# A change to a kernel

A Trainium2 kernel in Tile. Each change is traced through the code before it is run; then its result is given, and at the end why.

## The inputs

From the reference program:

~~~python
D_MODEL = 4096
BATCH = 1
SEQ = 128
DEPTH = 1
DEC_BATCH = 1
DEC_SEQ = 256
PAST_LEN = 128
GRID_W = 64
MIX_WIDTH = D_MODEL
RET_DK = 256
RET_DV = 256
RET_HEADS = D_MODEL // 512
RET_WIDTH = RET_HEADS * RET_DV
GDN_DK = 128
GDN_DV = 128
GDN_HEADS = D_MODEL // 256
GDN_WIDTH = GDN_HEADS * GDN_DV
CONV_K = 5
CHUNK = 64
ROPE_BASE = 10000.0
EPS = 1e-6
PROJ_SIZES = (RET_HEADS * RET_DK, RET_HEADS * RET_DK, RET_WIDTH, RET_WIDTH,
              GDN_HEADS * GDN_DK * 2 + GDN_WIDTH, GDN_WIDTH,
              GDN_HEADS, GDN_HEADS, GDN_HEADS, GDN_HEADS)
PROJ_DIM = sum(PROJ_SIZES)
kernel_name = "hybrid_retention_gdn_diffusion_step"
_first_inputs = setup_inputs
_narrow_inputs = setup_inputs
~~~

The reference program's inputs, by name, type and shape:

~~~text
x_prompt: float32 [1, 128, 4096]
x_sample: float32 [1, 256, 4096]
state_ret_fwd: float32 [1, 1, 8, 256, 256]
state_ret_bwd: float32 [1, 1, 8, 256, 256]
state_gdn_fwd: float32 [1, 1, 16, 128, 128]
state_gdn_bwd: float32 [1, 1, 16, 128, 128]
c: float32 [1, 4096]
c_ctx: float32 [4096]
w_ada: float32 [1, 4096, 12288]
b_ada: float32 [1, 12288]
norm_w: float32 [1, 4096]
w_in: float32 [1, 4096, 16448]
ret_decay_fwd: float32 [1, 8]
ret_decay_bwd: float32 [1, 8]
conv_w: float32 [1, 5, 6144]
gdn_a_log_fwd: float32 [1, 16]
gdn_a_log_bwd: float32 [1, 16]
gdn_dt_bias_fwd: float32 [1, 16]
gdn_dt_bias_bwd: float32 [1, 16]
gdn_norm_w: float32 [1, 128]
w_out: float32 [1, 4096, 4096]
final_norm_w: float32 [4096]
~~~

## The kernel

This version passes the check below. Parts that the changes do not touch are left out, as marked.

~~~python
from contextlib import ExitStack
import concourse.bass as bass
import concourse.tile as tile
from concourse import mybir
from concourse._compat import with_exitstack
F32 = mybir.dt.float32
F32R = mybir.dt.float32r
AF = mybir.ActivationFunctionType
ALU = mybir.AluOpType
AX = mybir.AxisListType
PSUM = bass.MemoryType.PSUM
DRAM = bass.MemoryType.DRAM
D = 4096
NK = 32
T = 384
EPS = 1e-6
NEG = -1e30
C_ID, C_TF, C_TB, C_NF, C_NB, C_ONE, C_SEL = 0, 128, 256, 384, 512, 640, 768
C_N = 770
R_ROPE, R_D, R_T = 0, 512, 896
R_N = 902
SEGS = ((0, 128), (128, 384))
SIZES = (2, 2, 2, 2, 4, 4, 4, 4, 4, 4)
LENT = (9, 13, 17, 21)
FIRST = (0, 1, 2, 3) + LENT
STAGES = (tuple((g, 0, 2) for g in FIRST),
# ... lines 27 to 34 left out
TAIL = 8
ADA_RING = 5
RAW_LIVE = 8
SLOT = 1000.0
PRE = 5
RING = 5
RAW_RING = 4
PACE = 1.4
CG = 166e3
CR = 45e3
COST = {"gates": 35e3, "gdn": CG, "ret": CR}
FMIN = 0.5
FLOOR = 600.0
GATE = 1500
FMAX = 1.0
MARGIN = 1200.0
MIN_SLOT = 500.0
AHEAD = 5
LAST = 10
XLEAD = 4
LEAD = 3
WAIT1 = 5000
WAIT2 = 8000
@with_exitstack
def hybrid_step(ctx: ExitStack, tc: tile.TileContext, x_prompt, x_sample, state_ret_fwd, state_ret_bwd,
                state_gdn_fwd, state_gdn_bwd, c, c_ctx, w_ada, b_ada, norm_w, w_in, ret_decay_fwd,
                ret_decay_bwd, conv_w, gdn_a_log_fwd, gdn_a_log_bwd, gdn_dt_bias_fwd, gdn_dt_bias_bwd,
                gdn_norm_w, w_out, final_norm_w, consts, rconsts, y_prompt, y_sample, new_ret_fwd,
                new_ret_bwd, new_gdn_fwd, new_gdn_bwd):
    nc = tc.nc
    V, A, G, PE, SP = nc.vector, nc.scalar, nc.gpsimd, nc.tensor, nc.sync
    ctx.enter_context(tc.manual_schedule())
    x_unit = [x_prompt[0], x_sample[0, 0:128], x_sample[0, 128:256]]
    y_unit = [y_prompt[0], y_sample[0, 0:128], y_sample[0, 128:256]]
    w_ada, w_in, w_out = w_ada[0], w_in[0], w_out[0]
    s_ret = (state_ret_fwd[0, 0], state_ret_bwd[0, 0])
    s_gdn = (state_gdn_fwd[0, 0], state_gdn_bwd[0, 0])
    n_ret = (new_ret_fwd[0, 0], new_ret_bwd[0, 0])
    n_gdn = (new_gdn_fwd[0, 0], new_gdn_bwd[0, 0])
    const = ctx.enter_context(tc.tile_pool(name="const", bufs=1))
    upool = ctx.enter_context(tc.tile_pool(name="upool", bufs=1))
    wpool = ctx.enter_context(tc.tile_pool(name="wpool", bufs=2))
    dpool = ctx.enter_context(tc.tile_pool(name="dpool", bufs=1, space=DRAM))
    ps_main = ctx.enter_context(tc.tile_pool(name="ps_main", bufs=1, space=PSUM))
    uh, ul = [None] * (NK // 2), [None] * (NK // 2)
    def pair(part, m, dtype=F32R):
        return upool.tile([128, 2, T], dtype, tag=f"{part}{m}", name=f"{part}{m}")
    def high(k):
        return uh[k // 2][:, k % 2]
    def low(k):
        return ul[k // 2][:, k % 2]
    ident = const.tile([128, 128], F32, name="ident")
    half_c = const.tile([128, 2, 12], F32, name="half_c")
    mid_ctx = ExitStack()
    mid = mid_ctx.enter_context(tc.tile_pool(name="mid", bufs=1))
    rawp = mid_ctx.enter_context(tc.tile_pool(name="rawp", bufs=1))
    neg = mid.tile([128, 2, 128], F32, name="neg")
    cw = mid.tile([128, 240], F32, name="cw")
    gnw = mid.tile([128, 1], F32, name="gnw")
    cst = mid.tile([128, 2 * NK + 32], F32, name="cst")
    sel = mid.tile([128, 2], F32, name="sel")
    rcon = mid.tile([128, R_N], F32, name="rcon")
    gt_beta = mid.tile([128, 2, 16, 3], F32, name="gt_beta")
    gt_ngc = mid.tile([128, 2, 16, 3], F32, name="gt_ngc")
    gt_eg = mid.tile([128, 2, 16, 3], F32, name="gt_eg")
    gt_neg = mid.tile([128, 2, 16, 3], F32, name="gt_neg")
    gt_egt = mid.tile([128, 2, 16, 3], F32, name="gt_egt")
    gt_ket = mid.tile([128, 2, 16, 3], F32, name="gt_ket")
    lgam = mid.tile([128, 2, 8], F32, name="lgam")
    rq_dec = mid.tile([128, 2, 2, 8], F32, name="rq_dec")
    rk_dec = mid.tile([128, 2, 8], F32, name="rk_dec")
    G.memset(half_c[:, 0], -0.5)
    G.memset(half_c[:, 1], 0.5)
    def power(out, x, plus):
        n = 1
        for v in x.shape[1:]:
            n *= v
        e = half_c[:, plus, 0:n]
        if len(x.shape) == 3:
            e = e.rearrange("p (a b) -> p a b", a=x.shape[1])
        elif len(x.shape) == 4:
            e = e.rearrange("p (a b c) -> p a b c", a=x.shape[1], b=x.shape[2])
        G.tensor_tensor(out, x, e, op=ALU.pow)
    d_part = dpool.tile([32, 128, 4 * T], F32, name="d_part")
    d_gc = dpool.tile([96, 128], F32, name="d_gc")
    d_m = [dpool.tile([48, 1024], F32, name=f"d_m{i}") for i in range(2)]
    d_x = [dpool.tile([48, 1024], F32, name=f"d_x{i}") for i in range(2)]
    d_mix = [dpool.tile([128, T], F32, name=f"d_mix{i}") for i in range(NK)]
    d_gate = dpool.tile([2, D], F32, name="d_gate")
    bg_list = []
    urgent = []
    clock = {"next": 0.0, "now": 0.0}
    left, due = {}, {}
    def pace(tag, ns):
        base = -ns if ns and ns < 0 else (SLOT if ns is None else max(MIN_SLOT, PACE * ns))
        if tag[0] not in COST:
            return base
        left[tag] = left.get(tag, COST[tag[0]]) - base
        if ns and ns < 0:
            return base
        kind, p = tag
        rem, end = max(left[tag], base), tag
        if kind != "gdn" and p < 7:
            rem, end = rem + COST["gdn"], ("gdn", p + 1)
        return max(FLOOR, base * min(FMAX, max(FMIN, (due[end] - clock["now"] - MARGIN) / rem)))
    def bg_step():
        while urgent:
            try:
                return pace(("urgent", 0), next(urgent[0]))
            except StopIteration:
                urgent.pop(0)
        while bg_list:
            tag, job = bg_list[0]
            try:
                return pace(tag, next(job))
            except StopIteration:
                bg_list.pop(0)
        return SLOT
    def bg_drain(tag=None):
        while bg_list and (tag is None or any(t == tag for t, _ in bg_list)):
            bg_step()
    def slot(ns):
        clock["now"] += ns
        clock["next"] -= ns
        if clock["next"] <= 0:
            clock["next"] = max(clock["next"], -SLOT) + bg_step()
    def load_piece(src, chunks, k0, nk, ring=None):
        shape = [128, nk, len(chunks), chunks[0][1]]
        if ring:
            raw = ring(shape)
        else:
            raw = wpool.tile(shape, F32, tag="raw", name="raw", bufs=RAW_RING)
        for i, (c0, cn) in enumerate(chunks):
            SP.dma_start(out=raw[:, :, i, :],
                         in_=src[k0 * 128:(k0 + nk) * 128, c0:c0 + cn].rearrange("(k p) n -> p k n", p=128))
        return raw
    def split_tile(raw, shape, place=None):
        if place:
            h, lo = place
        else:
            h = wpool.tile(shape, F32R, tag="wh", name="wh", bufs=RING)
            lo = wpool.tile(shape, F32R, tag="wl", name="wl", bufs=RING)
        A.copy(h, raw)
        V.tensor_tensor(lo, raw, h.bitcast(F32), op=ALU.subtract)
        return h, lo
    class Gemm:
        slots = 1920.0
        def __init__(self, kind, src, chunks, ks, done, pre=None, rows=None):
            self.kind, self.src, self.chunks, self.done, self.pre = kind, src, chunks, done, pre
            self.ks = ks
            self.rows = rows or (lambda k: k)
            self.ps = self.ps_alloc = self.raw = None
            self.batch, self.lend = 2, None
            self.hold = []
            self.pieces = [(self, i) for i in range(len(ks))]
        def prepare(self, i):
            if i % 2 == 0:
                self.raw = load_piece(self.src, self.chunks, self.rows(self.ks[i]), min(2, len(self.ks) - i))
            return split_tile(self.raw[:, i % 2], [128, 2, 256], self.lend and self.lend(i))
        def compute(self, i, hl):
            if self.ps is None:
                if self.ps_alloc:
                    self.ps = [self.ps_alloc(n) for n in range(3)]
                else:
                    if self.kind == "T":
                        while urgent:
                            bg_step()
                    shape, m = ([128, T], 4) if self.kind == "T" else ([128, 512], 3)
                    self.ps = [ps_main.tile(shape, F32, tag=f"mm{n}", name=f"mm{n}") for n in range(m)]
            if self.pre and i + PRE >= len(self.ks):
                self.pre()
                self.pre = None
            self.hold.append((i, hl))
            end = len(self.ks) - 1
            if i < end and (i == 0 or i > end - self.batch):
                return 1 if self.lend and self.lend(i) else 0
            for n, ps in enumerate(self.ps):
                for m, (h, lo) in self.hold:
                    k = self.ks[m]
                    st, sp = m == 0, m == end
                    if self.kind == "T":
                        wh = h[:, n // 2, (n % 2) * 128:(n % 2) * 128 + 128]
                        wl = lo[:, n // 2, (n % 2) * 128:(n % 2) * 128 + 128]
                        PE.matmul(ps, wh, high(k), start=st, stop=False)
                        PE.matmul(ps, wh, low(k), start=False, stop=False)
                        PE.matmul(ps, wl, high(k), start=False, stop=sp)
                        slot(3 * 160)
                    else:
                        a, b = high(k)[:, n * 128:n * 128 + 128], low(k)[:, n * 128:n * 128 + 128]
                        PE.matmul(ps, a, h, start=st, stop=False)
                        PE.matmul(ps, a, lo, start=False, stop=False)
                        PE.matmul(ps, b, h, start=False, stop=sp)
                        slot(3 * 213)
                if i == end:
                    self.done(n, ps)
            n = len([m for m, _ in self.hold if m == i or not (self.lend and self.lend(m))])
            self.hold = []
            return n
    class Gates:
        slots = 0.0
        def __init__(self, done):
            self.done = done
            self.ps = None
            self.pieces = [(self, i) for i in range(0, NK, 8)]
        def prepare(self, i):
            raw = load_piece(w_in, [(16384, 64)], i, 8)
            return split_tile(raw[:, :, 0], [128, 8, 64])
        def compute(self, i, hl):
            h, lo = hl
            if self.ps is None:
                self.ps = ps_main.tile([64, T], F32, tag="mm3", name="gps")
            for j in range(8):
                k = i + j
                PE.matmul(self.ps, h[:, j], high(k), start=(k == 0), stop=False)
                PE.matmul(self.ps, h[:, j], low(k), start=False, stop=False)
                PE.matmul(self.ps, lo[:, j], high(k), start=False, stop=(k == NK - 1))
            if i + 8 == NK:
                self.done(self.ps)
            return 1
    class Ada:
        slots = 450.0
        def __init__(self, c0, width, ps_alloc, done, ring=None):
            self.c0, self.width, self.ps_alloc, self.done, self.ring = c0, width, ps_alloc, done, ring
            self.ps = None
            self.pieces = [(self, i) for i in range(0, width // 256 * NK, 4)]
        def prepare(self, i):
            return load_piece(w_ada, [(self.c0 + 256 * (i // NK), 256)], i % NK, 4, self.ring)
        def compute(self, i, raw):
            if self.ps is None:
                self.ps = self.ps_alloc()
            cs = slice(256 * (i // NK), 256 * (i // NK) + 256)
            for q in range(4):
                k = i % NK + q
                PE.matmul(self.ps[32 * q:32 * q + 32, cs], cst[:, 2 * k:2 * k + 32], raw[:, q, 0],
                          start=(k < 4), stop=(k >= NK - 4), tile_position=(0, 32 * q))
            slot(450)
            if i + 4 == self.width // 256 * NK:
                self.done(self.ps)
            return 1
    class Do:
        slots = 0.0
        def __init__(self, fn, wall=False):
            self.fn, self.wall = fn, wall
            self.pieces = [(self, 0)]
        def prepare(self, i):
            return None
        def compute(self, i, hl):
            self.fn()
            return 1
    dues = {}
    def run_pieces(pieces):
        t = 0.0
        for obj, i in pieces:
            if (id(obj), i) in dues:
                due[dues[id(obj), i]] = t
            t += obj.slots
        ready, nxt = {}, 0
        out = {"do": 0, "ada": 0, "w": 0}
        room = {"do": len(pieces), "ada": ADA_RING - 1, "w": RING - 1}
        kind = lambda o: "do" if isinstance(o, Do) else ("ada" if isinstance(o, Ada) and o.ring else "w")
        for idx, (obj, i) in enumerate(pieces):
            while nxt < len(pieces) and (nxt <= idx or not getattr(pieces[nxt - 1][0], "wall", False) and out[kind(pieces[nxt][0])] < room[kind(pieces[nxt][0])]):
                o, j = pieces[nxt]
                ready[nxt] = o.prepare(j)
                out[kind(o)] += 1
                nxt += 1
            out[kind(obj)] -= obj.compute(i, ready.pop(idx))
    st_ctx = ExitStack()
    st = st_ctx.enter_context(tc.tile_pool(name="st", bufs=1))
    ps_st = st_ctx.enter_context(tc.tile_pool(name="ps_st", bufs=2, space=PSUM))
    con = st.tile([128, C_N], F32, tag="spill", name="con", bufs=2)
    boot = st.tile([64, 4, 128], F32, tag="spill", name="boot", bufs=2)
    crow = boot[:, 0]
    SP.dma_start(out=con, in_=consts)
    SP.dma_start(out=crow[0:32], in_=c_ctx.rearrange("(k p) -> k p", p=128))
    SP.dma_start(out=crow[32:64], in_=c[0].rearrange("(k p) -> k p", p=128))
    V.tensor_copy(ident, con[:, C_ID:C_ID + 128])
    V.tensor_copy(neg.rearrange("p d s -> p (d s)"), con[:, C_NF:C_NF + 256])
    V.tensor_copy(sel, con[:, C_SEL:C_SEL + 2])
    def psb():
        return ps_st.tile([128, 512], F32, tag="s", name="s")
    ps = psb()
    PE.transpose(ps[:, 0:64], crow, ident[0:64, 0:64])
    G.memset(cst[:, 2 * NK:], 0.0)
    A.activation(cst[:, 0:2 * NK].rearrange("p (k b) -> p b k", b=2), ps[:, 0:64].rearrange("p (b k) -> p b k", b=2), AF.Silu)
    brow, nrow, grow = boot[:, 1], boot[0:32, 2], boot[0:1, 3]
    vrow = st.tile([120, 2, 128], F32, tag="u32", name="vrow", bufs=2)
    G.dma_start(out=brow, in_=b_ada[0, 0:2 * D].rearrange("(k p) -> k p", p=128))
    G.dma_start(out=nrow, in_=norm_w[0].rearrange("(k p) -> k p", p=128))
    G.dma_start(out=grow, in_=gdn_norm_w[0:1, :])
    for i in range(2):
        n0 = 120 * i
        G.dma_start(out=vrow[:, i], in_=conv_w[0].rearrange("t (n p) -> (t n) p", p=128)[n0:n0 + 120])
    bT = st.tile([128, 64], F32, name="bT")
    nT = st.tile([128, 32], F32, name="nT")
    ps = psb()
# ... lines 331 to 339 left out
    ring = lambda shape: st.tile(shape, F32, tag="adar", name="adar", bufs=ADA_RING)
    sx = st.tile([128, 3, NK // 2], F32, name="sx")
    ss = st.tile([128, 3], F32, name="ssx")
    rx = st.tile([128, 3], F32, name="rx")
    xs = [pair("uh", m, F32).rearrange("p k (n c) -> p k n c", n=3) for m in range(NK // 2)]
    def xload(m):
        for n in range(3):
            xv = xs[m][:, :, n]
            SP.dma_start(out=xv, in_=x_unit[n][:, 256 * m:256 * m + 256].rearrange("p (k c) -> p k c", c=128))
            junk = st.tile([128, 2, 128], F32, tag="u32" if n < 2 else "asb", name="junk", bufs=2)
            if n < 2:
                A.activation(junk, xv, AF.Square, accum_out=sx[:, n, m:m + 1])
            else:
                V.tensor_tensor(junk, xv, xv, op=ALU.mult)
                V.tensor_reduce(sx[:, n, m:m + 1], junk, axis=AX.XY, op=ALU.add)
    def xnorm():
        V.tensor_reduce(ss, sx, axis=AX.X, op=ALU.add)
        V.tensor_scalar(ss, ss, scalar1=1.0 / D, scalar2=EPS, op0=ALU.mult, op1=ALU.add)
        power(rx, ss, 0)
        xscale(0)
        G.dma_start(out=rcon, in_=rconsts)
    shT = st.tile([128, NK, 2], F32, name="shT")
    mT = st.tile([128, NK, 2], F32, name="mT")
    bounds = [sum(SIZES[:i]) for i in range(len(SIZES) + 1)]
    def ada_done(s, which):
        k0, nk = bounds[s], SIZES[s]
        def done(ps):
            sb = st.tile([128, 512], F32, tag="asb", name="asb", bufs=2)
            A.copy(sb[:, 0:128 * nk], ps[:, 0:128 * nk])
            bg_list.append((("u", s), fin(sb)))
            if which:
                bg_list.append((("u", s), uprep(s)))
        def fin(sb):
            yield 1000
            p2 = psb()
            for q in range(nk):
                PE.transpose(p2[:, 128 * q:128 * q + 128], sb[:, 128 * q:128 * q + 128], ident)
            yield
            p2v = p2[:, 0:128 * nk].rearrange("p (q g b) -> p q b g", g=4, b=32)[:, :, 0:2]
            bb = bT[:, 32 * which + k0:32 * which + k0 + nk].unsqueeze(2).to_broadcast([128, nk, 2])
            out = (mT if which else shT)[:, k0:k0 + nk]
            V.tensor_reduce(out, p2v, axis=AX.X, op=ALU.add)
            V.tensor_tensor(out, out, bb, op=ALU.add)
            if which:
                V.scalar_tensor_tensor(out=out, in0=out, scalar=1.0,
                                       in1=nT[:, k0:k0 + nk].unsqueeze(2).to_broadcast([128, nk, 2]),
                                       op0=ALU.add, op1=ALU.mult)
        return done
    def xscale(s):
        for m in range(bounds[s] // 2, bounds[s + 1] // 2):
            for n in range(3):
                V.tensor_scalar(xs[m][:, :, n], xs[m][:, :, n], scalar1=rx[:, n:n + 1], scalar2=None, op0=ALU.mult)
    def uprep(s):
        for m in range(bounds[s] // 2, bounds[s + 1] // 2):
# ... lines 394 to 401 left out
            for j, ps in enumerate(pk):
                k = 2 * m + j
                u32 = st.tile([128, T], F32, tag="u32", name="u32", bufs=2)
# ... lines 405 to 412 left out
    groups = []
# ... lines 414 to 421 left out
    live = []
    def new_raw(owner):
        while len(live) >= RAW_LIVE:
            bg_drain(live[0])
            assert live[0] != owner
            o = live[0]
            while live and live[0] == o:
                live.pop(0)
        live.append(owner)
        return rawp.tile([128, 768], F32, tag="raw", name="rawt", bufs=RAW_LIVE)
    def part_done(g, first, k1):
        if g >= 4 and g not in LENT:
            return (spill_done(g, groups[g][0]),)
        pre, done = sum_done(g, None if first else "sbuf", False)
        if g in LENT:
            def pre():
                if first:
                    kept[g] = [pair("ul", NK // 2 - 2 * LENT.index(g) - 1 - i, F32).rearrange("p k t -> p (k t)")
                               for i in range(2)]
            if k1 == max(b for st in STAGES for h, _, b in st if h == g):
                add = done
                def done(n, ps):
                    add(n, ps)
                    if n == (3 if groups[g][0] == "T" else 2):
                        for i in range(2):
                            G.dma_start(out=d_part[g][:, 768 * i:768 * i + 768], in_=kept[g][i])
        return done, pre
    def sum_done(g, partial, last):
        kind, own, rt = groups[g][0], owner(g), rts[g // 2]
        def pre():
            if partial != "sbuf":
                kept[g] = [new_raw(own) for _ in range(2)]
            if partial == "dram":
                for i in range(2):
                    G.dma_start(out=kept[g][i], in_=d_part[g][:, 768 * i:768 * i + 768])
        def done(n, ps):
            box = kept[g]
            if kind == "T":
                t = box[n // 2][:, T * (n % 2):T * (n % 2) + T]
                if partial:
                    V.tensor_tensor(t, ps, t, op=ALU.add)
                else:
                    A.copy(t, ps)
            else:
                for i in range(2):
                    t = box[i][:, 256 * n:256 * n + 256]
                    if partial:
                        V.tensor_tensor(t, ps[:, 256 * i:256 * i + 256], t, op=ALU.add)
                    else:
                        (A.copy if i else V.tensor_copy)(t, ps[:, 256 * i:256 * i + 256])
            if last and n == (3 if kind == "T" else 2):
                for i, nm in enumerate("vz" if g % 2 else ("qk" if own[0] == "ret" else "kq")):
                    rt[nm] = box[i]
                if g % 2 == 0:
                    bg_list.append((own, gdn(own[1], rt) if own[0] == "gdn" else ret(own[1], rt)))
        return pre, done
    def spill_done(g, kind):
        box = {}
        def done(n, ps):
            if n == 0:
                box["t"] = st.tile([128, 4 * T], F32, tag="spill", name="spill", bufs=2)
            t = box["t"]
            if kind == "T":
                (A.copy if n % 2 else V.tensor_copy)(t[:, T * n:T * n + T], ps)
            else:
                for i in range(2):
                    o = 768 * i + 256 * n
                    (A.copy if i else V.tensor_copy)(t[:, o:o + 256], ps[:, 256 * i:256 * i + 256])
            if n == (3 if kind == "T" else 2):
                G.dma_start(out=d_part[g], in_=t)
        return done
    def interleave(a, b):
        out = []
        ia = ib = 0
        while ia < len(a) or ib < len(b):
            if ib >= len(b) or (ia < len(a) and ia * len(b) <= ib * len(a)):
                out.append(a[ia])
                ia += 1
            else:
                out.append(b[ib])
                ib += 1
        return out
    def ada_units(ada):
        return [ada[i:i + 2] for i in range(0, len(ada), 2)]
    def flat(units):
        return [p for u in units for p in (u if isinstance(u, list) else [u])]
    def ada_pieces(s):
        ps = [Ada(128 * bounds[s] + D * w, 128 * SIZES[s], lambda: ps_st.tile([128, 512], F32, tag="ada", name="ada"),
                  ada_done(s, w), ring) for w in range(2)]
        return ps[0].pieces + ps[1].pieces
# ... lines 512 to 515 left out
    pieces = xl[:XLEAD] + interleave(ada_pieces(0), xl[XLEAD:])
    ahead = ada_pieces(1)
    reached = {}
    for s, segs in enumerate(STAGES):
        gp = []
        for g, k0, k1 in segs:
# ... lines 522 to 530 left out
    def bank():
        return ps_bg.tile([128, 512], F32, tag="bg", name="bg")
    def conv(dst, x, ct):
        w = lambda t: cw[:, 48 * t + ct:48 * t + ct + 1]
        A.activation(dst, x, AF.Copy, scale=w(2))
        for t in (0, 1, 3, 4):
            o = t - 2
            for a, b in SEGS:
                lo, hi = max(a, a - o), min(b, b - o)
                V.scalar_tensor_tensor(out=dst[:, lo:hi], in0=x[:, lo + o:hi + o], scalar=w(t),
                                       in1=dst[:, lo:hi], op0=ALU.mult, op1=ALU.add)
            yield 650
    def softplus(x, y, s, ac):
        V.tensor_scalar(y, x, scalar1=-1.0, scalar2=None, op0=ALU.mult)
        V.tensor_tensor(y, y, x, op=ALU.min)
        A.activation(y, y, AF.Exp)
        yield 500
        V.tensor_scalar(s, y, scalar1=2.0, scalar2=None, op0=ALU.add)
        V.reciprocal(s, s)
        yield 1200
        V.tensor_tensor(s, s, y, op=ALU.mult)
        V.tensor_tensor(y, s, s, op=ALU.mult)
        V.tensor_scalar(ac, y, scalar1=2.0 / 17.0, scalar2=2.0 / 15.0, op0=ALU.mult, op1=ALU.add)
# ... lines 554 to 558 left out
        V.tensor_tensor(ac, ac, s, op=ALU.mult)
        V.tensor_scalar(x, x, scalar1=0.0, scalar2=None, op0=ALU.max)
        V.tensor_tensor(x, x, ac, op=ALU.add)
        yield 900
    def gates(graw):
        sh = [128, 2, 16, 3]
        gall = mx.tile([128, 4, 96], F32, tag="S", name="gall", bufs=2)
        ga, t1, t2, t3 = (gall[:, i].rearrange("p (d h n) -> p d h n", d=2, h=16) for i in range(4))
        con = mx.tile([128, 3, 128], F32, tag="acc", name="con2", bufs=2)
        par = mx.tile([128, 5, 16], F32, tag="d15", name="par", bufs=2)
        G.dma_start(out=con[:, 0:2], in_=consts[:, C_TF:C_TF + 256].rearrange("p (a b) -> p a b", a=2))
        G.dma_start(out=con[:, 2], in_=consts[:, C_ONE:C_ONE + 128])
# ... lines 571 to 577 left out
        ps = bank()
# ... lines 579 to 585 left out
        V.tensor_scalar(alog, alog, scalar1=-1.0, scalar2=None, op0=ALU.mult)
        yield
        yield from softplus(ga, t1, t2, t3)
        V.tensor_tensor(ga, ga, alog.unsqueeze(3).to_broadcast(sh), op=ALU.mult)
        yield
        yield
        ps = bank()
# ... lines 593 to 600 left out
        V.tensor_scalar(fl(gt_ngc), gc, scalar1=-1.0, scalar2=None, op0=ALU.mult)
# ... lines 602 to 605 left out
        V.tensor_scalar(fl(gt_neg), fl(gt_eg), scalar1=-1.0, scalar2=None, op0=ALU.mult)
        yield 1500
        ps = bank()
        PE.transpose(ps[0:96, 0:128], gc, ident)
        yield
        gT = mx.tile([96, 128], F32, tag="d15", name="gT", bufs=2)
        V.tensor_copy(gT, ps[0:96, 0:128])
        G.dma_start(out=d_gc, in_=gT)
        yield
        V.tensor_scalar(lgam, rdec, scalar1=-1.0, scalar2=None, op0=ALU.mult)
        r1, r2, r3 = (gall[:, i, 0:16].rearrange("p (d h) -> p d h", d=2) for i in (1, 2, 3))
        yield from softplus(lgam, r1, r2, r3)
        V.tensor_scalar(lgam, lgam, scalar1=-1.0, scalar2=None, op0=ALU.mult)
# ... lines 619 to 627 left out
        V.tensor_scalar(rq_dec, rq_dec, scalar1=1.0 / 16.0, scalar2=None, op0=ALU.mult)
    def u3(ap):
        return ap.rearrange("p (n t) -> p n t", n=3)
    def gdn(p, rt):
# ... lines 632 to 636 left out
        S = []
        for i, h in enumerate(heads):
            t = mx.tile([128, 2, T], F32, tag="gr", name="gr", bufs=2)
            G.dma_start(out=t, in_=d_gc.rearrange("(d h n) t -> h d (n t)", d=2, h=16)[h].partition_broadcast(128))
            gr.append(t)
            t = mx.tile([128, 2, 2, 128], F32, tag="S", name="S", bufs=2)
# ... lines 643 to 645 left out
        for x, base in ((kT, 16), (qT, 0)):
            acc = [mx.tile([128, T], F32, tag="acc", name="acc", bufs=2) for _ in range(2)]
# ... lines 648 to 653 left out
        ss = mx.tile([128, 2, 2, 3], F32, tag="ss", name="ss")
        rs = mx.tile([128, 2, 2, 3], F32, tag="rs", name="rs")
        nk = mx.tile([128, 2, 3], F32, tag="nk", name="nk")
        r2 = mx.tile([128, 2, 3], F32, tag="r2", name="r2")
        nb = mx.tile([128, 2, 2, 3], F32, tag="nb", name="nb")
        br = mx.tile([128, 2, 2, 3], F32, tag="br", name="br")
        kts = mx.tile([128, 2, 2, 3], F32, tag="kts", name="kts")
        cq = mx.tile([128, 2, 3], F32, tag="cq", name="cq")
# ... lines 662 to 676 left out
        V.tensor_scalar(ss, ss, scalar1=EPS, scalar2=None, op0=ALU.add)
# ... lines 678 to 689 left out
        for i in range(2):
            t = mx.tile([128, 4, 128], F32, tag="kt", name="kt", bufs=2)
# ... lines 692 to 699 left out
        U = mx.tile([128, 2, 6, 128], F32, tag="U", name="U")
# ... lines 701 to 721 left out
        dd = mx.tile([128, 12, 32], F32, tag="d15", name="dd", bufs=2)
# ... lines 723 to 732 left out
        M = mx.tile([128, 32, 32], F32, tag="M", name="M")
        G.dma_start(out=M[0:48].rearrange("p i j -> p (i j)"), in_=dm)
        yield
        tmp = mx.tile([128, 1024], F32, tag="tmp", name="tmp")
# ... lines 737 to 744 left out
        G.dma_start(out=dx, in_=M[0:48].rearrange("p i j -> p (i j)"))
# ... lines 746 to 771 left out
        P1 = mx.tile([128, 6, 32], F32, tag="d15", name="P1", bufs=2)
# ... lines 773 to 804 left out
        P2 = mx.tile([128, 6, 64], F32, tag="d15", name="P2", bufs=2)
# ... lines 806 to 822 left out
        acc = [mx.tile([128, T], F32, tag="acc", name="acc", bufs=2) for _ in range(2)]
# ... lines 824 to 841 left out
        wk = [mx.tile([128, 8, 128], F32, tag=tg, name="wk") for tg in ("M", "tmp")]
# ... lines 843 to 905 left out
        for i, h in enumerate(heads):
            o = mx.tile([128, 3, 128], F32, tag="d15", name="o", bufs=2)
# ... lines 908 to 917 left out
        c2 = mx.tile([128, 2, 3], F32, tag="c2", name="c2")
        V.tensor_tensor(c2, cq, cq, op=ALU.mult)
        V.tensor_tensor(c2, c2, ss[:, 0], op=ALU.mult)
        V.tensor_scalar(c2, c2, scalar1=1.0 / 128.0, scalar2=EPS, op0=ALU.mult, op1=ALU.add)
        power(c2, c2, 0)
        V.tensor_tensor(c2, c2, cq, op=ALU.mult)
# ... lines 924 to 936 left out
    def ret(h, rt):
        q, k = (rt[x].rearrange("p (n c) -> p n c", n=3) for x in "qk")
        S = mx.tile([128, 2, 2, 256], F32, tag="M", name="Sr")
        for d in range(2):
            G.dma_start(out=S[:, :, d], in_=s_ret[d][h].rearrange("(a p) v -> p a v", p=128))
        W = mx.tile([128, 1536], F32, tag="U", name="Wr")
        PT, Dm = W[:, 0:640], W[:, 640:1024]
        dif, Db = rcon[:, R_D:R_D + 384], W[:, 1024:1408]
        V.tensor_scalar(Dm, dif, scalar1=0.0, scalar2=lgam[:, 0, h:h + 1], op0=ALU.max, op1=ALU.mult)
        V.tensor_scalar(Db, dif, scalar1=0.0, scalar2=lgam[:, 1, h:h + 1], op0=ALU.min, op1=ALU.mult)
        yield 600
        V.tensor_tensor(Dm, Dm, Db, op=ALU.subtract)
# ... lines 949 to 952 left out
        for x in (q, k):
# ... lines 954 to 956 left out
            t = mx.tile([128, 4, 2, 2, 64], F32, tag="tmp", name="rt")
# ... lines 958 to 968 left out
        for nm, x in (("q", q), ("k", k)):
            t = mx.tile([128, 2, T], F32, tag="gr", name="qkT", bufs=2)
            for a in range(2):
# ... lines 972 to 974 left out
                yield
                (A.copy if a else V.tensor_copy)(t[:, a], ps[:, 0:T])
            tt[nm] = t
        kd = mx.tile([128, 2, 256], F32, tag="kt", name="kd", bufs=2)
# ... lines 979 to 990 left out
        for o, ps, dc in ((0, b1[:, 0:128], 128), (128, b1[:, 128:384], 128), (384, b2[:, 0:256], 0)):
# ... lines 992 to 995 left out
        for n in (1, 2):
            ps = bank()
            for a in range(2):
                PE.matmul(ps, qT[:, a, 128 * n:128 * n + 128], S[:, a].rearrange("p d v -> p (d v)"), start=(a == 0), stop=(a == 1))
            pq.append(ps)
            yield
        while "v" not in rt:
            yield
        v, gz = (rt[x].rearrange("p (n c) -> p n c", n=3) for x in "vz")
        A.activation(rt["z"], rt["z"], AF.Silu)
        b1, b2 = bank(), bank()
        PE.matmul(b1[:, 0:256], PT[:, 0:128], v[:, 0], start=True, stop=True)
        PE.matmul(b1[:, 256:512], PT[:, 128:256], v[:, 1], start=True, stop=False)
        PE.matmul(b1[:, 256:512], PT[:, 384:512], v[:, 2], start=False, stop=True)
        PE.matmul(b2[:, 0:256], PT[:, 256:384], v[:, 1], start=True, stop=False)
        PE.matmul(b2[:, 0:256], PT[:, 512:640], v[:, 2], start=False, stop=True)
        yield
        o = [mx.tile([128, 2, 256], F32, tag="S", name="o_r", bufs=2) for _ in range(2)]
        ov = [o[0][:, 0], o[0][:, 1], o[1][:, 0]]
        A.copy(o[0], b1.rearrange("p (n c) -> p n c", n=2))
        A.copy(o[1][:, 0], b2[:, 0:256])
        for n in (1, 2):
            for d in range(2):
# ... lines 1019 to 1021 left out
        ss = mx.tile([128, 3], F32, tag="ss", name="ssr")
        for n in range(3):
            A.activation(Db[:, 0:256], ov[n], AF.Square, accum_out=ss[:, n:n + 1])
        V.tensor_scalar(ss, ss, scalar1=1.0 / 256.0, scalar2=EPS, op0=ALU.mult, op1=ALU.add)
        power(ss, ss, 0)
        yield
        so = mx.tile([128, 2, 2, 256], F32, tag="tmp", name="so_r")
        for d in range(2):
            ps = bank()
            for a in range(2):
                PE.matmul(ps[:, 256 * a:256 * a + 256], kd[:, d, 128 * a:128 * a + 128], v[:, 0], start=True, stop=True)
            yield
            A.copy(so[:, d], ps.rearrange("p (a c) -> p a c", a=2))
            G.dma_start(out=n_ret[d][h].rearrange("(a p) v -> p a v", p=128), in_=so[:, d])
        for n in range(3):
# ... lines 1037 to 1039 left out
        for a in range(2):
            ps = bank()
            for n in range(3):
                PE.transpose(ps[:, 128 * n:128 * n + 128], ov[n][:, 128 * a:128 * a + 128], ident)
            yield
            t = rt["q"][:, T * a:T * a + T]
            (A.copy if a else V.tensor_copy)(t, ps[:, 0:T])
            G.dma_start(out=d_mix[2 * h + a], in_=t)
        yield
    def gate_done(i):
        def done(ps):
            sb = [mx.tile([128, T], F32, tag="gsb", name="gsb", bufs=2)[:, 0:256] for _ in range(2)]
            for j in range(2):
                A.copy(sb[j], ps[:, 256 * j:256 * j + 256])
            urgent.append(fin(ps, sb))
        def fin(ps, sb):
            yield GATE
            for j in range(2):
                PE.matmul(ps[0:2, 256 * j:256 * j + 256], sel, sb[j], start=True, stop=True)
            yield
            c0 = 512 * i
            for j in range(2):
                G.dma_start(out=sb[j][0:2], in_=b_ada[0, 2 * D + c0 + 256 * j:2 * D + c0 + 256 * j + 256].partition_broadcast(2))
            yield 2000
            for j in range(2):
                V.tensor_tensor(sb[j][0:2], ps[0:2, 256 * j:256 * j + 256], sb[j][0:2], op=ALU.add)
                G.dma_start(out=d_gate[:, c0 + 256 * j:c0 + 256 * j + 256], in_=sb[j][0:2])
        return done
    def gates_done(ps):
        graw = mx.tile([64, T], F32, tag="acc", name="graw", bufs=2)
        V.tensor_copy(graw, ps)
        bg_list.append((("gates", -1), gates(graw)))
    mx = ps_bg = x64 = None
    mx_ctx = ExitStack()
    def open_mixers():
        nonlocal mx, ps_bg, x64
        bg_drain()
        st_ctx.close()
        mx = mx_ctx.enter_context(tc.tile_pool(name="mx", bufs=1))
        ps_bg = mx_ctx.enter_context(tc.tile_pool(name="ps_bg", bufs=4, space=PSUM))
        x64 = [mx.tile([128, 6, 64], F32, name=f"x64_{d}") for d in range(2)]
        G.memset(x64[0][0:32, :, 32:64], 0.0)
        G.memset(x64[1][96:128, :, 0:32], 0.0)
    pieces += Do(open_mixers).pieces + Gates(gates_done).pieces
    ada_q = []
    for i in range(8):
        ada_q += Ada(2 * D + 512 * i, 512, lambda: ps_main.tile([128, 512], F32, tag="mm3", name="adg"), gate_done(i)).pieces
    for g, (kind, chunks) in enumerate(groups):
        k0 = reached.get(g, 0)
        pre, done = sum_done(g, ("dram" if g >= 4 else "sbuf") if k0 else None, True)
        gm = Gemm(kind, w_in, chunks, list(range(k0, NK)), done, pre)
        if g % 4 == 0 and g:
            dues[id(gm), max(0, len(gm.pieces) - PRE)] = ("gdn", g // 4 - 1)
        if kind == "T":
            pieces += gm.pieces
        else:
            n, rest = len(gm.pieces), 0
            if g % 2:
                rest = min(8, n // 2)
                cnt = len(ada_q) - 16 * (7 - g // 4)
            else:
                cnt = min(16, max(0, 16 * n // (n + NK - reached.get(g + 1, 0) - 8)))
            pieces += gm.pieces[:LEAD] + interleave(gm.pieces[LEAD:n - rest], ada_q[:cnt]) + gm.pieces[n - rest:]
            ada_q = ada_q[cnt:]
    assert not ada_q
    rowk = [(2 * (j // 4) if j % 4 >= 2 else 16 + 2 * (j // 4)) + j % 2 for j in range(NK)]
    mixl = {}
    def mix_load(j):
        bg_drain(("ret" if j // 2 % 2 else "gdn", j // 4))
        while urgent:
            bg_step()
        mixl[j] = mx.tile([128, T], F32, tag="gsb", name="mixl", bufs=2)
        G.dma_start(out=mixl[j], in_=d_mix[rowk[j]])
    def mix_put(j):
        A.copy(high(j), mixl[j])
        V.tensor_tensor(low(j), mixl[j], high(j).bitcast(F32), op=ALU.subtract)
    oc = {}
    def open_out():
        bg_drain()
        mx_ctx.close()
        mid_ctx.close()
        oc["sb"] = ctx.enter_context(tc.tile_pool(name="op", bufs=1))
        oc["ps"] = ctx.enter_context(tc.tile_pool(name="ps_out", bufs=1, space=PSUM))
        oc["hw"] = oc["sb"].tile([128, 3, D], F32, name="hw")
        oc["sq"] = oc["sb"].tile([128, 3, 8], F32, name="sq")
        oc["rstd"] = oc["sb"].tile([128, 3], F32, name="rstd")
    def final(n):
        hw, r = oc["hw"], oc["rstd"][:, n:n + 1]
        V.tensor_reduce(r, oc["sq"][:, n], axis=AX.X, op=ALU.add)
        V.tensor_scalar(r, r, scalar1=1.0 / D, scalar2=EPS, op0=ALU.mult, op1=ALU.add)
        power(r, r, 0)
# ... lines 1131 to 1140 left out
    def out_done(c0):
        box = {}
        cs = slice(c0, c0 + 512)
        def pre():
            if not oc:
                open_out()
            bg_drain(("out", c0 - 512))
            op = oc["sb"]
            box["x"] = op.tile([128, 3, 512], F32, tag="xo", name="xo", bufs=1)
            box["g"] = op.tile([128, 2, 512], F32, tag="go", name="go")
            box["w"] = op.tile([128, 512], F32, tag="wo", name="wo")
            G.dma_start(out=box["g"], in_=d_gate[:, cs].partition_broadcast(128))
            G.dma_start(out=box["w"], in_=final_norm_w[cs].partition_broadcast(128))
            for m in range(3):
                G.dma_start(out=box["x"][:, m], in_=x_unit[m][:, cs])
        def done(n, ps):
            bg_list.append((("out", c0), rest(n, ps)))
        def rest(n, ps):
            yield
            t = oc["sb"].tile([128, 512], F32, tag="to", name="to", bufs=3)
            V.tensor_tensor(t, ps, box["g"][:, min(n, 1)], op=ALU.mult)
            yield
            V.tensor_tensor(t, t, box["x"][:, n], op=ALU.add)
            yield
            V.tensor_tensor(oc["hw"][:, n, cs], t, box["w"], op=ALU.mult)
            A.activation(t, t, AF.Square, accum_out=oc["sq"][:, n, c0 // 512:c0 // 512 + 1])
            yield
            if c0 + 512 == D:
                yield from final(n)
        return pre, done
    def place(i):
        m = i - NK + LAST
        return m >= 0 and [t[m].rearrange("p k t -> p (k t)")[:, 0:512].rearrange("p (a b) -> p a b", a=2)
                           for t in (uh, ul)]
    for i in range(8):
        pre, done = out_done(512 * i)
        gm = Gemm("N", w_out, [(512 * i, 256), (512 * i + 256, 256)], list(range(NK)), done, pre,
                  rows=lambda k: rowk[k])
        if i % 2:
            gm.ps_alloc = lambda n: oc["ps"].tile([128, 512], F32, tag=f"o{n}", name=f"o{n}")
        if i == 7:
            gm.batch, gm.lend = LAST, place
        if i == 0:
            dues[id(gm), 27 - AHEAD] = ("gdn", 7)
            dues[id(gm), 29 - AHEAD] = ("ret", 7)
            seq = pieces[-AHEAD:] + gm.pieces
            del pieces[-AHEAD:]
            for j, piece in enumerate(seq):
                for m, fn in ((j - 2, mix_put), (j, mix_load)):
                    if 0 <= m < NK:
                        pieces += Do(lambda m=m, fn=fn: fn(m)).pieces
                pieces.append(piece)
        else:
            pieces += gm.pieces
    run_pieces(pieces)
    bg_drain()
_INS = ["x_prompt", "x_sample", "state_ret_fwd", "state_ret_bwd", "state_gdn_fwd", "state_gdn_bwd", "c", "c_ctx",
        "w_ada", "b_ada", "norm_w", "w_in", "ret_decay_fwd", "ret_decay_bwd", "conv_w", "gdn_a_log_fwd",
        "gdn_a_log_bwd", "gdn_dt_bias_fwd", "gdn_dt_bias_bwd", "gdn_norm_w", "w_out", "final_norm_w"]
_OUTS = [(1, 128, 4096), (1, 256, 4096), (1, 1, 8, 256, 256), (1, 1, 8, 256, 256), (1, 1, 16, 128, 128),
         (1, 1, 16, 128, 128)]
def _consts():
# ... lines 1203 to 1205 left out
    tb = np.ascontiguousarray(tf.T)
    sel = (i[:, None] % 32 == np.arange(2)[None, :]).astype(np.float32)
    neg = lambda m: np.where(m > 0, 0.0, NEG).astype(np.float32)
    con = np.concatenate([np.eye(128, dtype=np.float32), tf, tb, neg(tf), neg(tb), np.ones((128, 128), np.float32), sel], axis=1)
    f = np.float32
    inv = (f(10000.0) ** (-np.arange(64, dtype=f) / f(64))).astype(f)
# ... lines 1212 to 1217 left out
    rcon = np.concatenate([rope, d, cols], axis=1).astype(f)
    return np.ascontiguousarray(con), np.ascontiguousarray(rcon)
def kernel(**inputs):
    import numpy as _np
# ... lines 1222 to 1226 left out
    arrays, args = {}, []
    con, rcon = _consts()
    named = [(n, _np.ascontiguousarray(inputs[n])) for n in _INS] + [("consts", con), ("rconsts", rcon)]
    for name, a in named:
        arrays[f"in_{name}_dram"] = a
        args.append(nc.dram_tensor(f"in_{name}_dram", a.shape, _mybir.dt.from_np(a.dtype), kind="ExternalInput").ap())
    for i, shape in enumerate(_OUTS):
        args.append(nc.dram_tensor(f"out_{i}_dram", shape, F32, kind="ExternalOutput").ap())
    with _tile.TileContext(nc) as tc:
        hybrid_step(tc, *args)
    r = _run(nc, [arrays], core_ids=[0])
    return tuple(r.results[0][f"out_{i}_dram"] for i in range(len(_OUTS)))
~~~

## The check

Each version is built for the chip and then run in the instruction-level simulator with its race detector on. The run must end, and the outputs must be finite and agree with the reference within bounds. A version can fail by a data race, a semaphore race, a deadlock, NaN or inf, wrong values, a read of memory that it has not written, or a refusal by the build. The simulator fills memory that was never written with NaN and refuses most reads of bytes that still belong to an earlier tile. Tile gives a tile its slot at its first write; tiles of one tag take their slots in the order in which the code first writes them, while other ready work may be reordered; a deadlock over slots is found when the kernel is built.

## Change 1, to the kernel above

~~~diff
--- before.py
+++ after.py
@@ -53,6 +53,8 @@
 LAST = 10
 XLEAD = 4
 LEAD = 3
+GATE_W = 384
+GATE_END = 10
 WAIT1 = 5000
 WAIT2 = 8000
 @with_exitstack
@@ -85,14 +87,14 @@
         return ul[k // 2][:, k % 2]
     ident = const.tile([128, 128], F32, name="ident")
     half_c = const.tile([128, 2, 12], F32, name="half_c")
+    ones = const.tile([128, 32], F32, name="ones")
+    cst = const.tile([128, 2 * NK + 32], F32, name="cst")
     mid_ctx = ExitStack()
     mid = mid_ctx.enter_context(tc.tile_pool(name="mid", bufs=1))
     rawp = mid_ctx.enter_context(tc.tile_pool(name="rawp", bufs=1))
     neg = mid.tile([128, 2, 128], F32, name="neg")
     cw = mid.tile([128, 240], F32, name="cw")
     gnw = mid.tile([128, 1], F32, name="gnw")
-    cst = mid.tile([128, 2 * NK + 32], F32, name="cst")
-    sel = mid.tile([128, 2], F32, name="sel")
     rcon = mid.tile([128, R_N], F32, name="rcon")
     gt_beta = mid.tile([128, 2, 16, 3], F32, name="gt_beta")
     gt_ngc = mid.tile([128, 2, 16, 3], F32, name="gt_ngc")
@@ -103,6 +105,7 @@
     lgam = mid.tile([128, 2, 8], F32, name="lgam")
     rq_dec = mid.tile([128, 2, 2, 8], F32, name="rq_dec")
     rk_dec = mid.tile([128, 2, 8], F32, name="rk_dec")
+    G.memset(ones, 1.0)
     G.memset(half_c[:, 0], -0.5)
     G.memset(half_c[:, 1], 0.5)
     def power(out, x, plus):
@@ -158,6 +161,7 @@
         clock["next"] -= ns
         if clock["next"] <= 0:
             clock["next"] = max(clock["next"], -SLOT) + bg_step()
+    oc = {}
     def load_piece(src, chunks, k0, nk, ring=None):
         shape = [128, nk, len(chunks), chunks[0][1]]
         if ring:
@@ -168,6 +172,7 @@
             SP.dma_start(out=raw[:, :, i, :],
                          in_=src[k0 * 128:(k0 + nk) * 128, c0:c0 + cn].rearrange("(k p) n -> p k n", p=128))
         return raw
+    later = []
     def split_tile(raw, shape, place=None):
         if place:
             h, lo = place
@@ -176,6 +181,8 @@
             lo = wpool.tile(shape, F32R, tag="wl", name="wl", bufs=RING)
         A.copy(h, raw)
         V.tensor_tensor(lo, raw, h.bitcast(F32), op=ALU.subtract)
+        if later:
+            later.pop(0)()
         return h, lo
     class Gemm:
         slots = 1920.0
@@ -253,7 +260,7 @@
             return 1
     class Ada:
         slots = 450.0
-        def __init__(self, c0, width, ps_alloc, done, ring=None):
+        def __init__(self, c0, width, ps_alloc, done, ring):
             self.c0, self.width, self.ps_alloc, self.done, self.ring = c0, width, ps_alloc, done, ring
             self.ps = None
             self.pieces = [(self, i) for i in range(0, width // 256 * NK, 4)]
@@ -271,6 +278,51 @@
             if i + 4 == self.width // 256 * NK:
                 self.done(self.ps)
             return 1
+    class GateSum:
+        slots = 0.0
+        def __init__(self, c0, width):
+            self.c0, self.width = c0, width
+            self.pieces = [(self, i) for i in range(0, NK, 2)]
+        def prepare(self, i):
+            raw = load_piece(w_ada, [(2 * D + self.c0, self.width)], i, 2)
+            if i == 0:
+                tag = (lambda v: f"ga{v}") if oc else (lambda v: "gsb")
+                self.acc = [(oc["sb"] if oc else mx).tile([128, T], F32, tag=tag(v), name="gacc", bufs=2)
+                            for v in range(2)]
+            def add(q):
+                for v, acc in enumerate(self.acc):
+                    a, w = acc[:, 0:self.width], cst[:, 2 * (i + q) + v:2 * (i + q) + v + 1]
+                    if i + q == 0:
+                        V.tensor_scalar(a, raw[:, q, 0], scalar1=w, scalar2=None, op0=ALU.mult)
+                    else:
+                        V.scalar_tensor_tensor(out=a, in0=raw[:, q, 0], scalar=w, in1=a, op0=ALU.mult, op1=ALU.add)
+            while later:
+                later.pop(0)()
+            add(0)
+            if i + 2 < NK:
+                later.append(lambda: add(1))
+            else:
+                add(1)
+        def compute(self, i, hl):
+            if i + 2 == NK:
+                urgent.append(self.fin())
+            return 1
+        def fin(self):
+            n, sb = self.width // 2, self.acc[0]
+            parts = [(32 * q, q // 2, n * (q % 2)) for q in range(4)]
+            yield GATE
+            ps = ps_main.tile([128, T // 2], F32, tag="mm3", name="gsum")
+            for r, v, o in parts:
+                PE.matmul(ps[r:r + 32, 0:n], ones, self.acc[v][:, o:o + n], start=True, stop=True, tile_position=(0, r))
+            yield
+            for r, v, o in parts:
+                c0 = 2 * D + self.c0 + o
+                G.dma_start(out=sb[r:r + 32, 0:n], in_=b_ada[0, c0:c0 + n].partition_broadcast(32))
+            yield 2000
+            V.tensor_tensor(sb[:, 0:n], ps[:, 0:n], sb[:, 0:n], op=ALU.add)
+            for r, v, o in parts:
+                G.dma_start(out=d_gate[v:v + 1, self.c0 + o:self.c0 + o + n], in_=sb[r:r + 1, 0:n])
+            clock["gate"] = self.c0 + self.width
     class Do:
         slots = 0.0
         def __init__(self, fn, wall=False):
@@ -291,7 +343,7 @@
         ready, nxt = {}, 0
         out = {"do": 0, "ada": 0, "w": 0}
         room = {"do": len(pieces), "ada": ADA_RING - 1, "w": RING - 1}
-        kind = lambda o: "do" if isinstance(o, Do) else ("ada" if isinstance(o, Ada) and o.ring else "w")
+        kind = lambda o: "do" if isinstance(o, (Do, GateSum)) else ("ada" if isinstance(o, Ada) else "w")
         for idx, (obj, i) in enumerate(pieces):
             while nxt < len(pieces) and (nxt <= idx or not getattr(pieces[nxt - 1][0], "wall", False) and out[kind(pieces[nxt][0])] < room[kind(pieces[nxt][0])]):
                 o, j = pieces[nxt]
@@ -310,7 +362,6 @@
     SP.dma_start(out=crow[32:64], in_=c[0].rearrange("(k p) -> k p", p=128))
     V.tensor_copy(ident, con[:, C_ID:C_ID + 128])
     V.tensor_copy(neg.rearrange("p d s -> p (d s)"), con[:, C_NF:C_NF + 256])
-    V.tensor_copy(sel, con[:, C_SEL:C_SEL + 2])
     def psb():
         return ps_st.tile([128, 512], F32, tag="s", name="s")
     ps = psb()
@@ -1046,25 +1097,6 @@
             (A.copy if a else V.tensor_copy)(t, ps[:, 0:T])
             G.dma_start(out=d_mix[2 * h + a], in_=t)
         yield
-    def gate_done(i):
-        def done(ps):
-            sb = [mx.tile([128, T], F32, tag="gsb", name="gsb", bufs=2)[:, 0:256] for _ in range(2)]
-            for j in range(2):
-                A.copy(sb[j], ps[:, 256 * j:256 * j + 256])
-            urgent.append(fin(ps, sb))
-        def fin(ps, sb):
-            yield GATE
-            for j in range(2):
-                PE.matmul(ps[0:2, 256 * j:256 * j + 256], sel, sb[j], start=True, stop=True)
-            yield
-            c0 = 512 * i
-            for j in range(2):
-                G.dma_start(out=sb[j][0:2], in_=b_ada[0, 2 * D + c0 + 256 * j:2 * D + c0 + 256 * j + 256].partition_broadcast(2))
-            yield 2000
-            for j in range(2):
-                V.tensor_tensor(sb[j][0:2], ps[0:2, 256 * j:256 * j + 256], sb[j][0:2], op=ALU.add)
-                G.dma_start(out=d_gate[:, c0 + 256 * j:c0 + 256 * j + 256], in_=sb[j][0:2])
-        return done
     def gates_done(ps):
         graw = mx.tile([64, T], F32, tag="acc", name="graw", bufs=2)
         V.tensor_copy(graw, ps)
@@ -1081,27 +1113,20 @@
         G.memset(x64[0][0:32, :, 32:64], 0.0)
         G.memset(x64[1][96:128, :, 0:32], 0.0)
     pieces += Do(open_mixers).pieces + Gates(gates_done).pieces
-    ada_q = []
-    for i in range(8):
-        ada_q += Ada(2 * D + 512 * i, 512, lambda: ps_main.tile([128, 512], F32, tag="mm3", name="adg"), gate_done(i)).pieces
-    for g, (kind, chunks) in enumerate(groups):
-        k0 = reached.get(g, 0)
-        pre, done = sum_done(g, ("dram" if g >= 4 else "sbuf") if k0 else None, True)
-        gm = Gemm(kind, w_in, chunks, list(range(k0, NK)), done, pre)
-        if g % 4 == 0 and g:
-            dues[id(gm), max(0, len(gm.pieces) - PRE)] = ("gdn", g // 4 - 1)
-        if kind == "T":
-            pieces += gm.pieces
-        else:
-            n, rest = len(gm.pieces), 0
-            if g % 2:
-                rest = min(8, n // 2)
-                cnt = len(ada_q) - 16 * (7 - g // 4)
-            else:
-                cnt = min(16, max(0, 16 * n // (n + NK - reached.get(g + 1, 0) - 8)))
-            pieces += gm.pieces[:LEAD] + interleave(gm.pieces[LEAD:n - rest], ada_q[:cnt]) + gm.pieces[n - rest:]
-            ada_q = ada_q[cnt:]
-    assert not ada_q
+    gate_sums = [GateSum(c0, min(GATE_W, D - c0)).pieces for c0 in range(0, D, GATE_W)]
+    for p in range(8):
+        gp = []
+        for g in range(4 * p, 4 * p + 4):
+            kind, chunks = groups[g]
+            k0 = reached.get(g, 0)
+            pre, done = sum_done(g, ("dram" if g >= 4 else "sbuf") if k0 else None, True)
+            gm = Gemm(kind, w_in, chunks, list(range(k0, NK)), done, pre)
+            if g % 4 == 0 and g:
+                dues[id(gm), max(0, len(gm.pieces) - PRE)] = ("gdn", g // 4 - 1)
+            gp += gm.pieces
+        if p:
+            gp = gp[:LEAD] + interleave(gp[LEAD:-GATE_END], gate_sums.pop(0)) + gp[-GATE_END:]
+        pieces += gp
     rowk = [(2 * (j // 4) if j % 4 >= 2 else 16 + 2 * (j // 4)) + j % 2 for j in range(NK)]
     mixl = {}
     def mix_load(j):
@@ -1113,7 +1138,6 @@
     def mix_put(j):
         A.copy(high(j), mixl[j])
         V.tensor_tensor(low(j), mixl[j], high(j).bitcast(F32), op=ALU.subtract)
-    oc = {}
     def open_out():
         bg_drain()
         mx_ctx.close()
@@ -1146,6 +1170,7 @@
                 open_out()
             bg_drain(("out", c0 - 512))
             op = oc["sb"]
+            assert clock["gate"] >= c0 + 512
             box["x"] = op.tile([128, 3, 512], F32, tag="xo", name="xo", bufs=1)
             box["g"] = op.tile([128, 2, 512], F32, tag="go", name="go")
             box["w"] = op.tile([128, 512], F32, tag="wo", name="wo")
@@ -1172,6 +1197,7 @@
         m = i - NK + LAST
         return m >= 0 and [t[m].rearrange("p k t -> p (k t)")[:, 0:512].rearrange("p (a b) -> p a b", a=2)
                            for t in (uh, ul)]
+    behind = []
     for i in range(8):
         pre, done = out_done(512 * i)
         gm = Gemm("N", w_out, [(512 * i, 256), (512 * i + 256, 256)], list(range(NK)), done, pre,
@@ -1190,8 +1216,10 @@
                     if 0 <= m < NK:
                         pieces += Do(lambda m=m, fn=fn: fn(m)).pieces
                 pieces.append(piece)
+        elif i < 7:
+            behind += gm.pieces
         else:
-            pieces += gm.pieces
+            pieces += interleave(behind, [p for ps in gate_sums for p in ps]) + gm.pieces
     run_pieces(pieces)
     bg_drain()
 _INS = ["x_prompt", "x_sample", "state_ret_fwd", "state_ret_bwd", "state_gdn_fwd", "state_gdn_bwd", "c", "c_ctx",
~~~

### Trace

1. Diff, in order.
- New constants `GATE_W = 384`, `GATE_END = 10`.
- `ones` [128,32] is added to `const`; `cst` moves from `mid` to `const`; `sel` goes; `ones` gets a memset.
- `oc = {}` is created earlier.
- `later` is a list of deferred vector work, popped once per `split_tile`.
- `Ada` now requires `ring`.
- `GateSum`: raw tiles (tag "raw"), accumulators (`gsb` in `mx`, or `ga0`/`ga1` in `op`), one PSUM tile of tag `mm3`, writes to `d_gate`.
- `kind` counts GateSum as "do".
- `gate_done` and `ada_q` go; one GateSum per p = 1..7 is interleaved, the rest go among w_out products 1..6; an assert on `clock["gate"]` is added.

2. Column coverage. `range(0, 4096, 384)` gives 11 sums: ten of 384 and the last at 3840 with width 256. Seven are popped for p = 1..7 and cover 0..2687. Four remain, starting at 2688, 3072, 3456 and 3840. The source columns end at 8192+4096 = 12288, which equals 3·D. Coverage is complete.

3. Arithmetic. `cst` is filled so that column 2k+b belongs to row b of (c_ctx, c). `add(q)` takes `cst[:, 2*(i+q)+v]` with `raw[:, q, 0]`, whose partition p is weight row 128(i+q)+p. Trip 0 initialises by `tensor_scalar` at i+q = 0; k = 1 is deferred. Could k = 1 run after k = 2? `while later: later.pop(0)()` precedes `add(0)` of each trip, and the closure holds its own i and raw. At i = 30 the test `i + 2 < NK` is false, so k = 31 is added on the spot. All 32 terms are emitted before `compute(30)` queues `fin`.

4. `fin`. For n = 192 the parts are (0,0,0), (32,0,192), (64,1,0), (96,1,192). `ones` is [128,32], so each matmul puts the partition sum into 32 rows starting at r, with `tile_position=(0, r)`. Do four `start=True` groups in one bank clear each other? The Trainium skill's PSUM page states that the clear covers the bank in the written quadrants only; each part owns one quadrant. All use the same row tile, and that page allows different column tiles in one bank. The bias DMA then overwrites `sb[:, 0:n]`, bytes that the first matmul read; Tile orders that WAR. The vector add has one PSUM input, and row r goes to row v, columns c0+o onward. The reader takes row `min(n, 1)`, prompt first, which matches.

5. `mm3` sharing. Could `fin` allocate `mm3` while a T product holds it? The last gate piece follows just over 15/16 of `gp[LEAD:-10]`, near the end of p's list. `ret` reads its operands as natural (n c) layout, so p's closing groups are N products on mm0..mm2; the group list itself is left out. The next T product runs `while urgent: bg_step()` before allocating. No holder overlaps.

6. `gsb` reuse across p. The next sum's `prepare(0)` is looked ahead: at gp[0] the w room of 4 admits gp[0..3], and then the gate piece is prepared with unlimited room, before gp[0]'s compute would drain `urgent`. Is the earlier `fin` already emitted? Its paces are 1.4·1500 = 2100, 1000 and 2800, about 5900 plus a leftover pace. Ten N pieces supply about 10·1917 = 19170. `urgent` is served first, so the last reads of both old accumulators precede the new first write in emission order; vector does not wait on its own later work. This closes on the count.

7. Last `gsb` use. p = 7's `fin` is followed by mix loads on the same tag. `mix_load` has `while urgent: bg_step()` before its tile. The Do for j = 0 stands before pieces[-5], after the last gate piece. Closed.

8. Which pool the tail sums choose. `open_out` runs in w_out product 0 at i = 27 (27+5 ≥ 32). Before that compute, outstanding w pieces are 27..30. At 28 they are 28..31, four, so product 1's piece 0 is blocked and the gate behind it too. At 29 it is prepared, then the gate: `oc` already holds "sb". So `ga0`/`ga1` come from the open pool, never the closed `mx`.

9. Tail timing. `behind` has 192 pieces and there are 64 gate pieces, so gate j follows a[3j]. The sums end after a[45], a[93], a[141], a[189]. Product 5 calls `pre` at a[155] and needs 3072, ready near a[45]. Product 6 at a[187] needs 3584; the sum ending at 3840 finished near a[141]. Product 7 needs 4096: queued at a[189], and pieces 1..21 give about 40000 ns of slots before piece 27. Products 0..4 need at most 2560, below 2688. The assert holds, and each `d_gate` read is emitted after its writes. Two slots per `ga` tag cover consecutive sums.

10. Raw ring. A gate raw is [128,2,1,384], 768 floats, below the product's 1024. Three or more product pieces separate gates, so the raw four allocations back has all its readers emitted, `add(1)` included, since the next `split_tile` pops it. No cycle between SP and vector.

11. Space in the last phase, bytes per partition. upool 98304; wpool 4·4096 + 10·2048 = 36864; const 512+96+128+384 = 1120; op 49152+96+12+6144+4096+2048+6144, plus ga 4·1536 = 6144, is 73836. The sum is 210124 against about 212,800 (224 − 16 KiB, less small reserves); about 2,700 remain, a small rounding aside. Lines of `final` are left out and could hold a tile; nothing printed shows one. Earlier phases grow by about 120 bytes.

12. Remaining names. The late `cst` read is covered by its move to `const`. `sel` has no other printed reader. `ones` is memset before any use. The only `Ada` call passes `ring`. Accumulators, raw and scalars all start at partition 0, so the two-input vector rule on quadrants is met.

13. Forecast. No fault follows from the printed lines. The riskiest new access is the first write of the next `gsb` accumulator, prepared before the T product's drain; `gp[-GATE_END:]` closes it by giving `fin` ten pieces. The residual doubt is the margin of about 2,700 bytes with `final` partly unseen. A pass is expected.

Verdict before the run: it passes the check (chance of passing: 85 in 100).

### Result

The version passed the check. It also gave the right result on a Trainium2 chip.

## Why change 1 passed

A near version deadlocked:

~~~text
DeadlockException: Deadlock detected!
Tile gacc_27295 (needed by I-27297, InstTensorScalarPtr from kernel.py::298) is waiting for a slot of tag 'ga0' of pool 'op' (bufs=1); all of that tag's slots are held by gacc_26457.
Tile raw_27365 (needed by I-27366, InstDMACopy from kernel.py::172) is waiting for a slot of tag 'raw' (without tag= or offset=, a tile's tag is its name) of pool 'wpool' (bufs=4); all of that tag's slots are held by raw_27286, raw_27293, raw_27323, raw_27352.
If the tiles on a line above must be live at the same time, raise bufs= for their tag or give some of them another tag.
  line 1265, in kernel: with _tile.TileContext(nc) as tc:
~~~

From that version to this one:

~~~diff
--- before.py
+++ after.py
@@ -287,8 +287,6 @@
             raw = load_piece(w_ada, [(2 * D + self.c0, self.width)], i, 2)
             if i == 0:
-                while urgent:
-                    bg_step()
                 tag = (lambda v: f"ga{v}") if oc else (lambda v: "gsb")
-                self.acc = [(oc["sb"] if oc else mx).tile([128, T], F32, tag=tag(v), name="gacc", bufs=1 if oc else 2)
+                self.acc = [(oc["sb"] if oc else mx).tile([128, T], F32, tag=tag(v), name="gacc", bufs=2)
                             for v in range(2)]
             def add(q):
~~~

The tightest place is the first write of a new tail accumulator. `interleave(behind, ...)` puts tail gate piece j after a[3j], so one sum ends after a[45] and the next begins after a[48]. `room` for "w" is 4 and GateSum counts as "do". When a[45] is about to compute, a[45..48] are prepared, and the next sum's `prepare(0)` follows at once. Its `V.tensor_scalar` is therefore emitted before the earlier sum's `compute` at i = 30 has put `fin` on `urgent`.

In the near version `while urgent: bg_step()` cannot emit a `fin` that is not yet queued. With `bufs=1 if oc else 2` the new first write waits for a slot whose last users, `fin`'s matmuls, vector add and DMAs, come later in the code. The message fits: `gacc_27295` waits for `ga0`, held by `gacc_26457`, and all four `raw` slots stay held behind it.

Here `bufs=2` gives the new sum the other slot of `ga0` and `ga1`. The third sum starts around a[93] to a[96], long after the first sum's `fin` was queued behind a[45]. Under `gsb` the two slots hold only one sum's pair; there `GATE_END = 10` leaves ten pieces, at least 19170 ns of slots, for about 5900 ns of `fin` paces. The deciding rule is that a first write takes the slot and, under `tc.manual_schedule()`, holds up everything written after it on its engine until it gets one; the message confirms the wait for the slot.

The trace in hindsight. The forecast was right. The step that decided it was 9, with "Two slots per ga tag cover consecutive sums"; it gave the right reason in one line, without showing that the next `prepare(0)` precedes the earlier `compute` at i = 30. Step 8 worked out the same look-ahead for the choice of pool, and step 6 for `gsb`, which step 13 ranked as the riskiest access; the near run failed on `ga0` instead. Step 5 rested on the left-out group list for the closing products. Step 11 left `final` open: 210124 of about 212,800 bytes, and the pass settles that the space suffices. The chip result supports the four-quadrant `mm3` sums of step 4.

To carry over. Under `tc.manual_schedule()`, when work is prepared ahead of the compute that queues its predecessor's last readers, count slots at the look-ahead point: draining a queue there cannot emit a job not yet queued, so the tag needs a slot for each overlapping sum.
